# A change to a kernel

A Trainium2 kernel in Tile for eight cores. Each change is traced through the code before it is run; then its result is given, and at the end why.

## The inputs

From the reference program:

~~~python
D_MODEL = 1024
BATCH = 1
SEQ = 512
DEPTH = 1
HEAD_DIM = 64
D_MIX = D_MODEL
NSA_WIDTH = D_MIX // 2
NSA_HEADS = NSA_WIDTH // HEAD_DIM
NSA_KV_HEADS = 2
NSA_GQA = NSA_HEADS // NSA_KV_HEADS
KV_WIDTH = NSA_KV_HEADS * HEAD_DIM
CMP_BLOCK = 32
CMP_STRIDE = 16
CMP_HIDDEN = 2 * HEAD_DIM
SEL_BLOCK = 64
SEL_TOPK = 16
WINDOW = 512
Q_BLOCK = 64
N_BRANCH = 3
RWKV_WIDTH = D_MIX - NSA_WIDTH
RWKV_HEADS = RWKV_WIDTH // HEAD_DIM
DECAY_LORA = 64
AAA_LORA = 64
GATE_LORA = 128
D_FF = 4 * D_MODEL
RMS_EPS = 1e-6
GN_EPS = HEAD_DIM * 1e-5
NEG_BIG = -1e30
FORCED_SCORE = 1e6
NSA_SIZES = (NSA_WIDTH,) + (KV_WIDTH,) * 6 + (NSA_HEADS * N_BRANCH,)
RWKV_SIZES = (RWKV_WIDTH,) * 3 + (DECAY_LORA, AAA_LORA, GATE_LORA)
NSA_COLS = sum(NSA_SIZES)
RWKV_COLS = sum(RWKV_SIZES)
D_IN_PROJ = NSA_COLS + RWKV_COLS
kernel_name = 'hybrid_nsa_rwkv7_layer'
_first_inputs = setup_float32
_narrow_inputs = setup_float32
~~~

The reference program's inputs, by name, type and shape, before any split over the cores:

~~~text
x: bfloat16 [1, 512, 1024]
ln_mix_g: bfloat16 [1, 1024]
w_in: bfloat16 [1, 1024, 3096]
nsa_gate_b: bfloat16 [1, 24]
q_norm_g: bfloat16 [1, 64]
kc_norm_g: bfloat16 [1, 64]
ks_norm_g: bfloat16 [1, 64]
kw_norm_g: bfloat16 [1, 64]
cmp_k_pos: bfloat16 [1, 32, 64]
cmp_k_w1: bfloat16 [1, 2048, 128]
cmp_k_w2: bfloat16 [1, 128, 64]
cmp_v_pos: bfloat16 [1, 32, 64]
cmp_v_w1: bfloat16 [1, 2048, 128]
cmp_v_w2: bfloat16 [1, 128, 64]
rwkv_mu: bfloat16 [1, 1792]
rwkv_w0: bfloat16 [1, 512]
rwkv_w2: bfloat16 [1, 64, 512]
rwkv_a0: bfloat16 [1, 512]
rwkv_a2: bfloat16 [1, 64, 512]
rwkv_g2: bfloat16 [1, 128, 512]
rwkv_k_k: bfloat16 [1, 512]
rwkv_k_a: bfloat16 [1, 512]
rwkv_r_k: bfloat16 [1, 8, 64]
rwkv_lnx_w: bfloat16 [1, 512]
rwkv_lnx_b: bfloat16 [1, 512]
w_out: bfloat16 [1, 1024, 1024]
ln_ffn_g: bfloat16 [1, 1024]
w_ff1: bfloat16 [1, 1024, 4096]
w_ff2: bfloat16 [1, 4096, 1024]
~~~

## The kernel

This version passes the check below. Parts that the changes do not touch are left out, as marked.

~~~python
import numpy as np
import ml_dtypes
import concourse.bass as bass
from concourse import mybir
F32 = mybir.dt.float32
BF = mybir.dt.bfloat16
AF = mybir.ActivationFunctionType
OP = mybir.AluOpType
AX = mybir.AxisListType
T = 512
D = 1024
C1 = -0.5 * float(np.exp(-0.5))
NEG = -1.0e30
EIGHT = ("core_a", "core_b", "hbm")
def input_shard_spec():
    return {
        "nsa_gate_b": (None, EIGHT),
        "rwkv_w0": (None, EIGHT),
        "rwkv_a0": (None, EIGHT),
        "rwkv_w2": (None, None, EIGHT),
        "rwkv_a2": (None, None, EIGHT),
        "rwkv_g2": (None, None, EIGHT),
# ... lines 23 to 30 left out
def _bf16_constants():
    i = np.arange(128)
    ident = np.eye(128)
    half = (i[:, None] // 64 == i[None, :] // 64).astype(np.float64)
    pairmean = half / 64.0
    pairones = half
    center = np.eye(128) - pairmean
    row, col = i[:, None], i[None, :]
    same = row // 16 == col // 16
# ... lines 40 to 44 left out
    parts = [ident, pairmean, pairones, center, up_blk, lo_blk, lo_off, up_strict, up_incl]
    return np.concatenate([np.asarray(p, np.float32) for p in parts], axis=1).astype(ml_dtypes.bfloat16)
def _alibi_tables():
    p = np.arange(128)[:, None]
    s = np.arange(512)[None, :] - 384
    n = np.arange(32)[None, None, :]
    t = np.arange(128)[:, None, None] + 128 * np.arange(4)[None, :, None]
    dc = t - (n * 16 + 31)
    ok = (dc >= 0) & (n < 31)
    full = np.zeros((8, 128, 512 + 128), np.float32)
    for h in range(8):
        m = 2.0 ** -(h + 1)
        full[h, :, :512] = np.where(p >= s, -m * (p - s), NEG)
        full[h, :, 512:] = np.where(ok, -m * dc, NEG).reshape(128, 128)
    return full, ok.astype(np.float32).reshape(128, 128).astype(ml_dtypes.bfloat16)
def kernel(tc, ins, outs):
    nc = tc.nc
# ... lines 62 to 75 left out
    ):
        def bank(tag, bufs, dt=F32, p=128, f=512):
            return ps.tile([p, f], dt, name=tag, tag=tag, bufs=bufs)
        def mm(**kw):
            return bank("mm", 4, **kw)
        def cb(**kw):
            return bank("cb", 4, **kw)
        cst = keep.tile([128, 1152], BF, name="cst")
        tab = keep.tile([128, 640], F32, name="tab")
        valid = keep.tile([128, 4, 32], BF, name="valid")
# ... lines 86 to 93 left out
        wo = keep.tile([128, 8, 1024], BF, name="wo")
        f1 = keep.tile([128, 8, 2048], BF, name="f1")
        f2 = keep.tile([128, 16, 1024], BF, name="f2")
        xres = keep.tile([128, 1024], BF, name="xres")
        mine = keep.tile([128, 2, 4, 128], BF, name="mine")
        va = keep.tile([128, 8], F32, name="va")
        vec = keep.tile([128, 46], F32, name="vec")
        eps = keep.tile([128, 4], F32, name="eps")
        zer = keep.tile([128, 128], BF, name="zer")
        nc.gpsimd.memset(zer[:], 0.0)
        onesb = keep.tile([128, 4], BF, name="onesb")
        nc.gpsimd.memset(onesb[:], 1.0)
        onesf = keep.tile([128, 64], F32, name="onesf")
# ... lines 107 to 113 left out
        warm = sb.tile([128, 512], BF, name="warm", tag="sqy")
        nc.gpsimd.memset(warm[:], 0.5)
        xt_ = [pr.tile([128, 1024], BF, name="x", tag="x", bufs=4) for _ in range(4)]
        xd = ins["x"][0].rearrange("(t p) d -> p t d", p=128)
        gbc = pr.tile([128, 1024], BF, name="gbc")
        wi = ins["w_in"][0].rearrange("(k p) c -> p k c", p=128)
        w_lo = pr.tile([128, 8, 128], BF, name="w_lo")
        w_xg = pr.tile([128, 8, 128], BF, name="w_xg")
        w_kq = pr.tile([128, 8, 2, 64], BF, name="w_kq")
        w_vr = pr.tile([128, 8, 2, 64], BF, name="w_vr")
        w_ks = sb.tile([128, 8, 2, 64], BF, name="w_ks")
        w_kv = sb.tile([128, 8, 2, 64], BF, name="w_kv")
        w_tm = sb.tile([128, 8, 131], BF, name="w_tm")
        R0 = 1304
        ra = pr.tile([8, 128], BF, name="ra")
        rb_ = sb.tile([46, 128], BF, name="rb")
# ... lines 130 to 152 left out
        w2d = sb.tile([128, 2, 64], BF, name="w2d")
        nc.gpsimd.dma_start(out=w2d[0:64, 0, :], in_=ins["rwkv_w2"][0])
        nc.gpsimd.dma_start(out=w2d[64:128, 0, :], in_=ins["rwkv_a2"][0])
        g2 = sb.tile([128, 64], BF, name="g2")
# ... lines 157 to 162 left out
        cw1 = sb.tile([128, 2, 16, 128], BF, name="cw1")
        cw2 = sb.tile([128, 2, 64], BF, name="cw2")
# ... lines 165 to 169 left out
        gb = sb.tile([128, 3], BF, name="gb")
# ... lines 171 to 180 left out
        ss = sb.tile([128, 4], F32, name="ss")
        rsd = sb.tile([128, 4], F32, name="rsd")
        xT = sb.tile([128, 8, 512], BF, name="xT")
        junk = pr.tile([128, 1024], BF, name="junk", bufs=1)
        ENG = mybir.EngineType
        b13 = []
        def proj_tiles2(p, parts, toks):
            for o, ws in parts:
                for t in toks:
                    i = t % 2
                    for k in range(8):
                        for p0, w in ws:
                            m = w.shape[-1]
                            nc.tensor.matmul(p[p0 : p0 + m, o + i * 128 : o + i * 128 + 128], lhsT=w[:, k, :], rhs=xT[:, k, t * 128 : t * 128 + 128], start=(k == 0), stop=(k == 7))
        def proj13(hf, toks):
            proj_tiles2(b13[hf], ((0, [(0, w_lo)]), (256, [(0, w_kq[:].rearrange("p k a c -> p k (a c)"))])), toks)
# ... lines 197 to 199 left out
        for _ in range(14):
            nc.tensor.matmul(pwm[:], lhsT=warm[:, 0:128], rhs=warm[:], start=True, stop=True)
        for t in range(4):
            nc.scalar.activation(junk[:], xt_[t][:], AF.Square, accum_out=ss[:, t : t + 1])
            nc.gpsimd.tensor_scalar(out=ss[:, t : t + 1], in0=ss[:, t : t + 1], scalar1=1.0 / D, scalar2=1e-6, op0=OP.mult, op1=OP.add)
            last_pow = nc.gpsimd.tensor_tensor(out=rsd[:, t : t + 1], in0=ss[:, t : t + 1], in1=eps[:, 2:3], op=OP.pow)
            nc.vector.scalar_tensor_tensor(out=xt_[t][:], in0=xt_[t][:], scalar=rsd[:, t : t + 1], in1=gbc[:], op0=OP.mult, op1=OP.mult)
        nc.gpsimd.tensor_copy(w2d[:, 1, :], w2d[:, 0, :])
        b13.append(mm())
        b13.append(mm())
        for t in range(4):
            pt = cb(dt=BF, f=1024)
# ... lines 212 to 226 left out
        omu = keep.tile([128, 4], F32, name="omu")
        nc.vector.tensor_scalar(out=omu[:], in0=va[:, 0:4], scalar1=-1.0, scalar2=1.0, op0=OP.mult, op1=OP.add)
        gs = keep.tile([128, 4], F32, name="gs")
        nc.gpsimd.memset(gs[0:64, 0:2], 0.5)
        nc.vector.tensor_scalar(out=gs[64:128, 0:1], in0=va[64:128, 5:6], scalar1=0.5, scalar2=None, op0=OP.mult)
        nc.vector.tensor_scalar(out=gs[64:128, 1:2], in0=va[64:128, 5:6], scalar1=-0.5, scalar2=1.0, op0=OP.mult, op1=OP.add)
        hb = keep.tile([128, 2], F32, name="hb")
        nc.vector.tensor_scalar(out=hb[:], in0=va[:, 6:8], scalar1=0.5, scalar2=None, op0=OP.mult)
# ... lines 235 to 238 left out
        def rdma(**kw):
            i1 = nc.gpsimd.dma_start(**kw)
            tc.add_manual_dep(i1.ins, last_pow.ins.name, nosync(), reason="after the norms")
# ... lines 242 to 251 left out
        for nm, pool in (("z3", pr), ("z4", pr), ("z1", sb), ("z2", sb)):
            zs[nm] = pool.tile([128, 512], F32, name=nm)
        bnd = pr.tile([128, 4], F32, name="bnd")
        def shift_mix(p, n0, n, rows, j, nm, prev=None):
            z = zs[nm][rows]
            nc.scalar.activation(z[:, n0 : n0 + n], p, AF.Identity, scale=omu[rows, j : j + 1])
            nc.vector.scalar_tensor_tensor(out=z[:, n0 + 1 : n0 + n], in0=p[:, 0 : n - 1], scalar=va[rows, j : j + 1], in1=z[:, n0 + 1 : n0 + n], op0=OP.mult, op1=OP.add)
            if prev is not None:
                nc.vector.scalar_tensor_tensor(out=z[:, n0 : n0 + 1], in0=prev, scalar=va[rows, j : j + 1], in1=z[:, n0 : n0 + 1], op0=OP.mult, op1=OP.add)
            return z[:, n0 : n0 + n]
        f32t = lambda nm, p=128, pool=pr: pool.tile([p, 512], F32, name=nm)
        lo = pr.tile([128, 512], BF, name="lo")
        thw, tha, e2, ea = (f32t(n) for n in ("thw", "tha", "e2", "ea"))
        gf, tg_ = tha, zs["z4"]
        sg = sb.tile([128, 512], BF, name="sg")
        ones = pr.tile([128, 256], F32, name="ones")
        nc.gpsimd.memset(ones[:], 1.0)
        Ls = pr.tile([128, 513], F32, name="Ls")
        nc.gpsimd.memset(Ls[:, 0:1], 0.0)
        wst = sb.tile([64, 4], F32, name="wst")
        sqk = pr.tile([128, 512], BF, name="sqk")
        ssk = pr.tile([128, 4], F32, name="ssk")
        rsk = pr.tile([128, 4], F32, name="rsk")
        bk = sb.tile([128, 4, 128], BF, name="bk")
        ar = sb.tile([128, 4, 2, 128], BF, name="ar")
        vb = pr.tile([128, 512], BF, name="vb")
        vt = sb.tile([128, 4, 64], BF, name="vt")
        bkt = sb.tile([128, 4, 128], BF, name="bkt")
        tanhs = []
        c4 = lambda ap: ap.rearrange("p (c t) -> p c t", t=128)
        def window(ap, n):
            return bass.AP(tensor=ap.tensor, offset=ap.offset, ap=[list(ap.ap[0]), [128, 2], [1, n]])
        d1 = pr.tile([128, 4, 129], F32, name="d1")
        qf = sb.tile([128, 512], F32, name="qf")
        def head_a(hf):
# ... lines 287 to 293 left out
            z3 = shift_mix(pb_[:, 0:256], s, 256, slice(0, 128), 2, "z3", bnd[:, 0:1] if hf else None)
            tanhs.append(nc.scalar.activation(lo[0:64, hs], z3[0:64], AF.Tanh))
            nc.vector.tensor_copy(lo[64:128, hs], z3[64:128])
            z1 = shift_mix(pb_[0:64, 256:512], s, 256, slice(0, 64), 0, "z1", bnd[0:64, 1:2] if hf else None)
            nc.scalar.activation(sqk[0:64, hs], z1, AF.Square, scale=va[0:64, 4:5])
            nc.gpsimd.tensor_copy(zs["z1"][64:128, hs], z1)
            pwa, pab = cb(), cb()
            nc.tensor.matmul(pwa[:, 0:256], lhsT=w2d[0:64].rearrange("p a c -> p (a c)"), rhs=lo[0:64, hs], start=True, stop=True)
            nc.tensor.matmul(pab[:, 0:256], lhsT=w2d[64:128].rearrange("p a c -> p (a c)"), rhs=lo[64:128, hs], start=True, stop=True)
            tanhs.append(nc.scalar.activation(thw[:, hs], pwa[:, 0:256], AF.Tanh, scale=0.5, bias=hb[:, 0:1]))
            tanhs.append(nc.scalar.activation(tha[:, hs], pab[:, 0:256], AF.Tanh, scale=0.5, bias=hb[:, 1:2]))
        def head_a2(hf):
            s = 256 * hf
            cs = slice(2 * hf, 2 * hf + 2)
            psk = cb()
            for i in range(2):
                nc.tensor.matmul(psk[:, i : i + 1], lhsT=sqk[0:64, s + i * 128 : s + i * 128 + 128], rhs=pairones[0:64, 0:1], start=True, stop=True)
            nc.vector.tensor_scalar(out=ssk[:, cs], in0=psk[:, 0:2], scalar1=1e-24, scalar2=None, op0=OP.max)
            nc.gpsimd.tensor_tensor(out=rsk[:, cs], in0=ssk[:, cs], in1=eps[:, 2:4], op=OP.pow)
        prks = {}
        def head_b1(hf):
            s = 256 * hf
            hs = slice(s, s + 256)
            cs = slice(2 * hf, 2 * hf + 2)
            z1 = zs["z1"][:, hs]
            dg = pr.tile([128, 2, 128], F32, name="dg", bufs=2)
            nc.vector.tensor_tensor(out=dg[:], in0=ident.unsqueeze(1).broadcast_to([128, 2, 128]), in1=rsk[:, cs].unsqueeze(2).broadcast_to([128, 2, 128]), op=OP.mult)
            prk = cb()
            nc.tensor.matmul(prk[0:64, 0:256], lhsT=onesf[:], rhs=dg[:].rearrange("p a t -> p (a t)"), start=True, stop=True)
            prks[hf] = prk
        def head_b2(hf):
# ... lines 325 to 328 left out
            prk = prks[hf]
            nc.vector.tensor_tensor_scan(out=Ls[:, 1 + s : 257 + s], data0=thw[:, hs], data1=ones[:], initial=Ls[:, s : s + 1] if hf else 0.0, op0=OP.add, op1=OP.add)
            mid = c4(Ls[:, 1 + s : 257 + s])[:, :, 63:64]
            nc.vector.tensor_tensor(out=d1[:, cs, :], in0=window(Ls[:, s : s + 257], 129), in1=mid.broadcast_to([128, 2, 129]), op=OP.subtract)
            nc.scalar.activation(e2[:, hs], d1[:, cs, 1:129], AF.Exp, scale=-C1)
            nc.scalar.activation(ea[0:64, hs], d1[0:64, cs, 0:128], AF.Exp, scale=C1)
            nc.scalar.activation(ea[64:128, hs], d1[64:128, cs, 1:129], AF.Exp, scale=C1)
            nc.gpsimd.tensor_scalar(out=gf[:, hs], in0=tha[:, hs], scalar1=gs[:, 0:1], scalar2=gs[:, 1:2], op0=OP.mult, op1=OP.add)
            nc.vector.tensor_tensor(out=gf[:, hs], in0=gf[:, hs], in1=e2[:, hs], op=OP.mult)
            nc.vector.scalar_tensor_tensor(out=z1[0:64], in0=z1[0:64], scalar=va[0:64, 4:5], in1=prk[0:64, 0:256], op0=OP.mult, op1=OP.mult)
# ... lines 339 to 341 left out
        def r_part(hf):
            s = 256 * hf
            hs = slice(s, s + 256)
            cs = slice(2 * hf, 2 * hf + 2)
            z2 = zs["z2"][:, hs]
            nc.vector.tensor_tensor(out=ar[64:128, cs, 1, :], in0=c4(z2[64:128]), in1=c4(ea[64:128, hs]), op=OP.mult)
            nc.scalar.copy(ar[0:64, cs, 1, :], ar[64:128, cs, 1, :])
        i64 = ident[0:64, 0:64]
        v2 = lambda ap: ap.rearrange("p (c a) -> p c a", c=2)
        def evac(dst, src, eng):
            if eng == 0:
                nc.vector.tensor_copy(dst, src)
            else:
                nc.scalar.copy(dst, src)
# ... lines 356 to 358 left out
        def tl(name, *shape):
            tag = {"ee20": "q40", "ee21": "q41", "ee40": "q80", "ee41": "q81", "ee0": "q20", "ee1": "q21", "xa10": "s10", "xa11": "s11", "xa20": "s20", "xa21": "s21", "xa30": "s30", "xa31": "s31"}.get(name, name)
            return md.tile([128, *shape], BF, name=name, tag=tag)
        sqn = {"q2": 0, "q4": 1, "q8": 0, "ee2": 0, "ee4": 1}
        def squares(h, src, name, want=(0, 1)):
            dst = tl(name + str(h.i), 2, 2, 128)
            p = cb()
            for i in range(2):
                for a in want:
                    nc.tensor.matmul(p[:, i * 256 + a * 128 : i * 256 + a * 128 + 128], lhsT=src(i, 1 - a), rhs=src(i, a), start=True, stop=True)
            pv_ = p[:].rearrange("p (c a t) -> p c a t", c=2, a=2)
            if len(want) == 2:
                evac(dst[:], pv_, (sqn[name] + h.i + 1) % 2)
            else:
                evac(dst[:, :, want[0], :], pv_[:, :, want[0], :], (sqn[name] + h.i + 1) % 2)
            return dst
        def apply(h, lhs, rhs, name, add=True):
            dst = tl(name + str(h.i), 2, 128)
            p = cb()
            for i in range(2):
                o = p[:, i * 128 : i * 128 + 128]
                nc.tensor.matmul(o, lhsT=lhs(i), rhs=rhs[:, i], start=True, stop=True)
            pv_ = p[:, 0:256].rearrange("p (c t) -> p c t", c=2)
            if add:
                nc.vector.tensor_tensor(out=dst[:], in0=pv_, in1=rhs[:], op=OP.add)
            else:
                nc.vector.tensor_copy(dst[:], pv_)
            return dst
        def s_pre(h):
            pt = cb()
            for i in range(2):
                c = 2 * h.i + i
                nc.tensor.matmul(pt[:, 128 + i * 128 : 256 + i * 128], lhsT=bk[:, c, :], rhs=ident, start=True, stop=True)
                nc.tensor.matmul(pt[:, i * 64 : i * 64 + 64], lhsT=vb[0:64, c * 128 : c * 128 + 128], rhs=center[0:64, 0:64], start=True, stop=True)
            cs = slice(2 * h.i, 2 * h.i + 2)
            nc.scalar.copy(vt[:, cs], v2(pt[:, 0:128]))
            nc.scalar.copy(bkt[:, cs], v2(pt[:, 128:384]))
        def s_mats(h):
            h.dd, h.oo, h.ak, h.rk, h.rb = (tl(n + str(h.i), 2, k * 128) for n, k in (("dd", 2), ("oo", 1), ("ak", 1), ("rk", 1), ("rb", 1)))
            pA = cb()
            for i in range(2):
                c = 2 * h.i + i
                nc.tensor.matmul(pA[:, i * 128 : i * 128 + 128], lhsT=bk[0:64, c], rhs=ar[0:64, c, 0], start=True, stop=True)
                nc.tensor.matmul(pA[:, 256 + i * 128 : 384 + i * 128], lhsT=ar[0:64, c, 0], rhs=bk[0:64, c], start=True, stop=True)
            nc.vector.tensor_tensor(out=h.dd[:].rearrange("p a (c t) -> p a c t", c=2), in0=pA[:].rearrange("p (a c t) -> p a c t", a=2, c=2), in1=m_dd.rearrange("p (a t) -> p a t", a=2).unsqueeze(2).broadcast_to([128, 2, 2, 128]), op=OP.mult)
            nc.scalar.copy(h.oo[:], v2(pA[:, 256:512]))
            nc.gpsimd.tensor_tensor(out=h.oo[:], in0=h.oo[:], in1=m_off.unsqueeze(1).broadcast_to([128, 2, 128]), op=OP.mult)
        def s_mats2(h):
            pB, pC = cb(), cb()
            for i in range(2):
                c = 2 * h.i + i
                nc.tensor.matmul(pB[:, i * 256 : i * 256 + 256], lhsT=bk[64:128, c], rhs=ar[64:128, c].rearrange("p a t -> p (a t)"), start=True, stop=True)
                nc.tensor.matmul(pC[:, i * 128 : i * 128 + 128], lhsT=bk[0:64, c], rhs=ar[0:64, c, 1], start=True, stop=True)
            raw = md.tile([128, 3, 2, 128], BF, name="raw", bufs=2)
            nc.scalar.copy(raw[:, 0:2], pB[:].rearrange("p (c a t) -> p a c t", c=2, a=2))
            nc.scalar.copy(raw[:, 2], v2(pC[:, 0:256]))
            bc = lambda m: m.unsqueeze(1).broadcast_to([128, 2, 128])
            nc.gpsimd.tensor_tensor(out=h.ak[:], in0=raw[:, 0], in1=bc(m_us), op=OP.mult)
            nc.gpsimd.tensor_tensor(out=h.rb[:], in0=raw[:, 2], in1=bc(m_ui), op=OP.mult)
            nc.gpsimd.tensor_tensor(out=h.rk[:], in0=raw[:, 1], in1=bc(m_ui), op=OP.mult)
        def s_q2(h):
            h.q2 = squares(h, lambda i, a: h.dd[:, 1 - a, i * 128 : i * 128 + 128], "q2")
            h.s1 = tl("s1" + str(h.i), 2, 128)
            nc.gpsimd.tensor_tensor(out=h.s1[:], in0=v2(h.dd[:, 0]), in1=ident.unsqueeze(1).broadcast_to([128, 2, 128]), op=OP.add)
        def s_xr(h):
            h.xr = tl("xr" + str(h.i), 2, 128)
            p = cb()
            for i in range(2):
                c = 2 * h.i + i
                nc.tensor.matmul(p[:, i * 128 : i * 128 + 64], lhsT=ar[0:64, c, 0], rhs=i64, start=True, stop=True)
                nc.tensor.matmul(p[:, i * 128 + 64 : i * 128 + 128], lhsT=h.ak[:, i], rhs=vt[:, c], start=True, stop=True)
            nc.scalar.copy(h.xr[:], v2(p[:, 0:256]))
        def s_q4(h):
            h.q4 = squares(h, lambda i, a: h.q2[:, i, a], "q4")
            h.s2 = apply(h, lambda i: h.q2[:, i, 0], h.s1, "s2")
        def s_q8(h):
            h.q8 = squares(h, lambda i, a: h.q4[:, i, a], "q8", want=(0,))
            h.s3 = apply(h, lambda i: h.q4[:, i, 0], h.s2, "s3")
        def s_s4(h):
            h.s4 = apply(h, lambda i: h.q8[:, i, 0], h.s3, "s4")
        def s_ee(h):
            h.ee = tl("ee" + str(h.i), 2, 2, 128)
            p = cb()
            for i in range(2):
                nc.tensor.matmul(p[:, i * 256 : i * 256 + 128], lhsT=h.s4[:, i], rhs=h.oo[:, i], start=True, stop=True)
                nc.tensor.matmul(p[:, i * 256 + 128 : i * 256 + 256], lhsT=h.oo[:, i], rhs=h.s4[:, i], start=True, stop=True)
            evac(h.ee[:], p[:].rearrange("p (c a t) -> p c a t", c=2, a=2), h.i)
            h.x1 = apply(h, lambda i: h.s4[:, i], h.xr, "xa1", add=False)
        def s_ee2(h):
            h.ee2 = squares(h, lambda i, a: h.ee[:, i, a], "ee2")
            h.x2 = apply(h, lambda i: h.ee[:, i, 1], h.x1, "xa2")
        def s_ee4(h):
            h.ee4 = squares(h, lambda i, a: h.ee2[:, i, a], "ee4", want=(1,))
            h.x3 = apply(h, lambda i: h.ee2[:, i, 1], h.x2, "xa3")
        def s_xf(h):
            h.xf = apply(h, lambda i: h.ee4[:, i, 1], h.x3, "xa4")
        qt = md.tile([64, 4, 128], BF, name="qt")
        hw = md.tile([64, 3, 64], F32, name="hw")
        gt = md.tile([64, 2, 64], BF, name="gt")
        ms = md.tile([64, 4, 64], BF, name="ms")
        def s_state(h):
            cset = (0, 1) if h.i == 0 else (2,)
            pG = cb()
            for n_, c in enumerate(cset):
                i = c - 2 * h.i
                o = pG[0:64, n_ * 64 : n_ * 64 + 64]
                nc.tensor.matmul(o, lhsT=bkt[:, c, 0:64], rhs=h.xf[:, i, 64:128], start=True, stop=False)
                nc.tensor.matmul(o, lhsT=bkt[:, c, 64:128], rhs=vt[:, c], start=False, stop=True)
                if c > 0:
                    o = pG[0:64, 128:192]
                    nc.tensor.matmul(o, lhsT=h.xf[:, i, 0:64], rhs=bkt[:, c, 0:64], start=True, stop=False)
                    nc.tensor.matmul(o, lhsT=i64, rhs=i64, start=False, stop=True)
            nc.scalar.copy(gt[:, h.i], pG[0:64, 128:192])
            n = len(cset)
            c0 = cset[0]
            nc.vector.tensor_tensor(out=hw[:, c0 : c0 + n], in0=pG[0:64, 0 : n * 64].rearrange("p (c v) -> p c v", c=n), in1=wst[:, c0 : c0 + n].unsqueeze(2).broadcast_to([64, n, 64]), op=OP.mult)
            if h.i == 0:
                nc.vector.tensor_copy(ms[:, 1], hw[:, 0])
            pQ = cb()
            for i in range(2):
                c = 2 * h.i + i
                o = pQ[0:64, i * 128 : i * 128 + 128]
                nc.tensor.matmul(o, lhsT=h.xf[:, i, 0:64], rhs=h.rb[:, i], start=True, stop=False)
                nc.tensor.matmul(o, lhsT=i64, rhs=ar[0:64, c, 1], start=False, stop=True)
            nc.scalar.copy(qt[:, 2 * h.i : 2 * h.i + 2], v2(pQ[0:64, 0:256]))
        def s_state2(h):
            c = 1 + h.i
            pm = cb()
            nc.tensor.matmul(pm[0:64, 0:64], lhsT=gt[:, c - 1], rhs=ms[:, c], start=True, stop=True)
            nc.vector.scalar_tensor_tensor(out=ms[:, c + 1], in0=pm[0:64, 0:64], scalar=wst[:, c : c + 1], in1=hw[:, c], op0=OP.mult, op1=OP.add)
        gg = md.tile([64, 512], F32, name="gg", tag="w_ks")
        gw = md.tile([64, 512], F32, name="gw", tag="gbc")
        rk = md.tile([128, 512], BF, name="rk", tag="vb")
        bv = md.tile([64, 512], F32, name="bv", tag="e2")
        sqy = md.tile([128, 512], BF, name="sqy", tag="sqy")
        rsy = md.tile([64, 512], F32, name="rsy", tag="junk")
        z2 = zs["z2"]
        def s_gate():
            pg = cb()
            nc.tensor.matmul(pg[0:64, :], lhsT=g2[:], rhs=sg[:], start=True, stop=True)
            nc.scalar.copy(gg[:], pg[0:64, :])
            nc.gpsimd.tensor_tensor(out=c4(rk[64:128]), in0=ar[64:128, :, 1, :], in1=bk[64:128], op=OP.mult)
            pb = cb()
            nc.tensor.matmul(pb[0:64, :], lhsT=rkm[64:128], rhs=rk[64:128], start=True, stop=True)
            nc.vector.tensor_tensor(out=bv[:], in0=pb[0:64, :], in1=z2[0:64], op=OP.mult)
            nc.gpsimd.tensor_scalar(out=bv[:], in0=bv[:], scalar1=vec[0:64, 1:2], scalar2=None, op0=OP.add)
            nc.gpsimd.tensor_tensor(out=bv[:], in0=bv[:], in1=gg[:], op=OP.mult)
            nc.gpsimd.tensor_scalar(out=gw[:], in0=gg[:], scalar1=vec[0:64, 0:1], scalar2=None, op0=OP.mult)
        def s_out(h):
            hs = slice(256 * h.i, 256 * h.i + 256)
            cs = slice(2 * h.i, 2 * h.i + 2)
            pY = cb()
            for i in range(2):
                c = 2 * h.i + i
                o = pY[0:64, i * 128 : i * 128 + 128]
                nc.tensor.matmul(o, lhsT=vt[:, c], rhs=h.rk[:, i], start=True, stop=False)
                nc.tensor.matmul(o, lhsT=h.xf[:, i, 64:128], rhs=h.rb[:, i], start=False, stop=(c == 0))
                if c > 0:
                    nc.tensor.matmul(o, lhsT=ms[:, c], rhs=qt[:, c], start=False, stop=True)
            nc.scalar.activation(sqy[0:64, hs], pY[0:64, 0:256], AF.Square)
            nc.vector.tensor_tensor(out=gw[:, hs], in0=pY[0:64, 0:256], in1=gw[:, hs], op=OP.mult)
        def s_out2(h):
            hs = slice(256 * h.i, 256 * h.i + 256)
            cs = slice(2 * h.i, 2 * h.i + 2)
            pvr = cb()
            nc.tensor.matmul(pvr[0:64, 0:256], lhsT=pairmean[0:64, 0:64], rhs=sqy[0:64, hs], start=True, stop=True)
            rsqrt_into(rsy[:, hs], pvr[0:64, 0:256], eps[0:64, 1:2])
            nc.vector.tensor_tensor(out=rsy[:, hs], in0=rsy[:, hs], in1=gw[:, hs], op=OP.mult)
            nc.vector.tensor_tensor(out=mine[64:128, 0, cs, :], in0=c4(rsy[:, hs]), in1=c4(bv[:, hs]), op=OP.add)
            nc.vector.tensor_copy(mine[64:128, 1, cs, :], mine[64:128, 0, cs, :])
        hv[0].i, hv[1].i = 0, 1
        h0, h1 = hv
        wv = lambda w: w[:].rearrange("p k a c -> p k (a c)")
        fillers = []
        def fill(n):
            for _ in range(n):
                if fillers:
                    fillers.pop(0)()
        def drain_to(mark):
            while mark not in done and fillers:
                fillers.pop(0)()
        done = set()
        late = {}
        def rsqrt_into(dst, src, bias, scale=1.0):
            i1 = nc.scalar.activation(dst, src, AF.Ln, scale=scale, bias=bias)
            tc.add_manual_dep(i1.ins, pre.ins.name, nosync(), reason="table order")
            nc.scalar.activation(dst, dst, AF.Exp, scale=-0.5)
        def add_project(w, after, mark):
            box = []
            def step(k):
                if k == 0:
                    box.append(mm())
                p = box[0]
                nc.tensor.matmul(p[:], lhsT=w[:, k, :], rhs=xT[:, k, :], start=(k == 0), stop=(k == 7))
                if k == 7:
                    late[mark] = lambda: after(p)
                    done.add(mark)
            fillers.extend((lambda k=k: step(k)) for k in range(8))
        kf = sb.tile([128, 512], F32, name="kf", tag="z3")
        kcs = md.tile([128, 2, 8, 34], BF, name="kcs")
        vsw = sb.tile([128, 4, 128], BF, name="vsw")
        gl = sb.tile([128, 4, 3], F32, name="gl")
        def after_ks(p):
            nc.scalar.copy(kf[:], p[:])
        def after_vr(p):
            shift_mix(p[:], 0, 512, slice(0, 128), 1, "z2")
            nc.gpsimd.tensor_copy(vb[0:64, :], zs["z2"][0:64])
        def after_kv(p):
            for j in range(2):
                src = p[64 * j : 64 * j + 64].rearrange("p (n a u) -> p u a n", a=8, u=2)
                nc.scalar.copy(kcs[0:64, j, :, 1:33], src[:, 0])
                nc.vector.tensor_copy(kcs[64:128, j, :, 1:33], src[:, 1])
        def after_xg(p):
            shift_mix(p[:], 0, 512, slice(0, 128), 3, "z4")
            z4 = zs["z4"]
            nc.gpsimd.tensor_scalar(out=z4[:], in0=z4[:], scalar1=-1.0, scalar2=80.0, op0=OP.mult, op1=OP.min)
            nc.scalar.activation(z4[:], z4[:], AF.Exp)
            nc.scalar.activation(z4[:], z4[:], AF.Ln, bias=1.0)
            nc.scalar.activation(sg[:], z4[:], AF.Exp, scale=-1.0)
        def add_values():
            box = {}
            def step(t, k0):
                if t % 2 == 0 and k0 == 0:
                    box[t // 2] = mm()
                p = box[t // 2]
                o = p[:, (t % 2) * 131 : (t % 2) * 131 + 131]
                for k in (k0, k0 + 1):
                    nc.tensor.matmul(o, lhsT=xT[:, k, t * 128 : t * 128 + 128], rhs=w_tm[:, k, :], start=(k == 0), stop=(k == 7))
                if t % 2 and k0 == 6:
                    pv_ = p[:, 0:262].rearrange("p (t n) -> p t n", t=2)
                    ts_ = slice(t - 1, t + 1)
                    nc.scalar.copy(vsw[:, ts_], pv_[:, :, 0:128])
                    nc.vector.tensor_tensor(out=gl[:, ts_], in0=pv_[:, :, 128:131], in1=gb[:].unsqueeze(1).broadcast_to([128, 2, 3]), op=OP.add)
                    if t == 3:
                        nc.vector.tensor_scalar(out=gl[:], in0=gl[:], scalar1=-40.0, scalar2=None, op0=OP.max)
                        nc.scalar.activation(gl[:], gl[:], AF.Exp, scale=-1.0)
                        nc.vector.tensor_scalar(out=gl[:], in0=gl[:], scalar1=1.0, scalar2=None, op0=OP.add)
            fillers.extend((lambda t=t, k=k: step(t, k)) for t in range(4) for k in range(0, 8, 2))
        nrm = {}
        def norm_sq(p, rows, name):
            sq = sb.tile([128, 512], BF, name=name + "_sq", tag={"qn": "lo", "kn": "kn_sq"}[name])
            nc.gpsimd.tensor_tensor(out=sq[rows], in0=p[rows], in1=p[rows], op=OP.mult)
            nrm[name] = sq
        def head_norm(p, rows, gvec, name):
            sq = nrm[name]
            pm_ = mm()
            nc.tensor.matmul(pm_[rows], lhsT=pairmean[rows, rows], rhs=sq[rows], start=True, stop=True)
            rs = sb.tile([128, 512], F32, name=name + "_rs", tag={"qn": "w_kq", "kn": "w_lo"}[name])
            rsqrt_into(rs[rows], pm_[rows], eps[rows, 0:1])
            o = sb.tile([128, 512], BF, name=name)
            nc.vector.scalar_tensor_tensor(out=o[rows], in0=p[rows], scalar=gvec[rows], in1=rs[rows], op0=OP.mult, op1=OP.mult)
            return o
        U = [(3, 0), (3, 1), (2, 0), (2, 1), (1, 0), (1, 1), (0, 0), (0, 1)]
        hy = md.tile([128, 2, 31], F32, name="hy")
        hh = md.tile([128, 2, 31], BF, name="hh")
        vcm = md.tile([32, 64], BF, name="vcm")
        sqc = md.tile([64, 31], BF, name="sqc")
        rsc = md.tile([64, 31], F32, name="rsc")
        kcn = md.tile([64, 32], BF, name="kcn")
        hx = md.tile([128, 2, 31], F32, name="hx")
        hb2 = md.tile([128, 2], F32, name="hb2")
        cbx = {}
        def add_compress():
            def step(j, a0):
                if j == 0 and a0 == 0:
                    cbx["ph"] = mm()
                    nc.tensor.matmul(cbx["ph"][:, 0:66], lhsT=zer[:], rhs=cst[:, 0:66], start=True, stop=False)
                ph = cbx["ph"]
                for a in range(a0, a0 + 4):
                    u = 0 if a < 8 else 1
                    nc.tensor.matmul(ph[:, j * 33 + u : j * 33 + u + 32], lhsT=cw1[:, j, a, :], rhs=kcs[:, j, a % 8, 2 * u : 2 * u + 32], start=False, stop=(j == 1 and a == 15))
            fillers.extend((lambda j=j, a=a: step(j, a)) for j in range(2) for a in range(0, 16, 4))
        def compress_gelu():
            ph = cbx["ph"]
            phv = ph[:, 0:66].rearrange("p (j n) -> p j n", j=2)
            nc.scalar.copy(hb2[:], phv[:, :, 0])
            nc.vector.tensor_tensor(out=hb2[:], in0=phv[:, :, 32], in1=hb2[:], op=OP.add)
            nc.vector.tensor_tensor(out=hx[:], in0=phv[:, :, 1:32], in1=hb2[:].unsqueeze(2).broadcast_to([128, 2, 31]), op=OP.add)
            nc.vector.tensor_tensor(out=hy[:], in0=hx[:], in1=hx[:], op=OP.mult)
            nc.vector.tensor_scalar(out=hy[:], in0=hy[:], scalar1=0.044715, scalar2=1.0, op0=OP.mult, op1=OP.add)
            nc.vector.scalar_tensor_tensor(out=hy[:], in0=hy[:], scalar=-2.0 * float(np.sqrt(2.0 / np.pi)), in1=hx[:], op0=OP.mult, op1=OP.mult)
            nc.vector.tensor_scalar(out=hy[:], in0=hy[:], scalar1=60.0, scalar2=None, op0=OP.min)
            nc.scalar.activation(hy[:], hy[:], AF.Exp)
            nc.vector.tensor_scalar(out=hy[:], in0=hy[:], scalar1=1.0, scalar2=None, op0=OP.add)
            nc.vector.reciprocal(hy[:], hy[:])
            nc.vector.tensor_tensor(out=hh[:], in0=hx[:], in1=hy[:], op=OP.mult)
        def compress_b():
            ph = cbx["ph"]
            pk, pk2 = ph[:, 128:256], ph[:, 256:320]
            nc.tensor.matmul(pk[0:64, 0:31], lhsT=cw2[:, 0], rhs=hh[:, 0], start=True, stop=True)
            nc.tensor.matmul(pk[0:31, 64:128], lhsT=hh[:, 1], rhs=cw2[:, 1], start=True, stop=True)
            nc.scalar.copy(vcm[0:31], pk[0:31, 64:128])
            nc.scalar.activation(sqc[:], pk[0:64, 0:31], AF.Square)
        def compress_c():
            ph = cbx["ph"]
            pk, pk2 = ph[:, 128:256], ph[:, 256:320]
            nc.tensor.matmul(pk2[0:64, 0:31], lhsT=pairmean[0:64, 0:64], rhs=sqc[:], start=True, stop=True)
            rsqrt_into(rsc[:], pk2[0:64, 0:31], eps[0:64, 0:1])
            nc.gpsimd.memset(kcn[:], 0.0)
            nc.vector.scalar_tensor_tensor(out=kcn[:, 0:31], in0=pk[0:64, 0:31], scalar=vec[0:64, 5:6], in1=rsc[:], op0=OP.mult, op1=OP.mult)
        den = md.tile([128, 4, 3], F32, name="den")
        wg = md.tile([128, 4, 3], F32, name="wg")
        pOs = []
        def get_pO():
            if not pOs:
                pOs.append(mm())
                nc.tensor.matmul(pOs[0][:], lhsT=zer[:], rhs=cst[:, 0:512], start=True, stop=False)
            return pOs[0]
        def busy(n, stop=False):
            nc.tensor.matmul(get_pO()[64:128, 0:n], lhsT=zer[:, 0:64], rhs=cst[:, 0:n], start=False, stop=stop)
        pes = {}
        def unit_a(t, b):
            n = 128 * (t + 1)
            h0 = b * 64
            pS = mm()
            nc.tensor.matmul(pS[:, 0:n], lhsT=qn[h0 : h0 + 64, t * 128 : t * 128 + 128], rhs=kn[h0 : h0 + 64, 0:n], start=True, stop=True)
            sS = md.tile([128, 512], F32, name="sS", tag="x", bufs=4)
            nm = md.tile([128, 1], F32, name="nm", bufs=4)
            nc.vector.tensor_tensor_reduce(out=sS[:, 0:n], in0=pS[:, 0:n], in1=tab[:, 512 - n : 512], scale=-1.0, scalar=3.0e38, op0=OP.add, op1=OP.min, accum_out=nm[:])
            pe = md.tile([128, 512], BF, name="pe", bufs=4)
            wc = wg[:, t, b + 1 : b + 2]
            nc.scalar.activation(pe[:, 0:n], sS[:, 0:n], AF.Exp, scale=-1.0, bias=nm[:], accum_out=den[:, t, b + 1 : b + 2])
            nc.vector.tensor_tensor(out=wc, in0=den[:, t, b + 1 : b + 2], in1=gl[:, t, b + 1 : b + 2], op=OP.mult)
            nc.vector.reciprocal(wc, wc)
            nc.vector.tensor_scalar(out=pe[:, 0:n], in0=pe[:, 0:n], scalar1=wc, scalar2=None, op0=OP.mult)
            pes[(t, b)] = pe
        def unit_b(t, b):
            pe = pes[(t, b)]
            n = 128 * (t + 1)
            h0 = b * 64
            pT = cb(dt=BF, f=1024)
            for j in range(t + 1):
                nc.tensor.transpose(pT[:, j * 128 : j * 128 + 128], pe[:, j * 128 : j * 128 + 128], ident)
            pTs = md.tile([128, 512], BF, name="pTs", bufs=3)
            evac(pTs[:, 0:n], pT[:, 0:n], 1 - b)
            pes[(t, b)] = pTs
        def unit_c(t, b):
            h0 = b * 64
            pTs = pes[(t, b)]
            pO = get_pO()
            for j in range(t + 1):
                nc.tensor.matmul(pO[0:64, t * 128 : t * 128 + 128], lhsT=vsw[:, j, h0 : h0 + 64], rhs=pTs[:, j * 128 : j * 128 + 128], start=False, stop=((t, b) == U[-1]))
        def cmp_attn():
            psc = cb()
            for t in range(4):
                nc.tensor.matmul(psc[:, t * 32 : t * 32 + 32], lhsT=qn[0:64, t * 128 : t * 128 + 128], rhs=kcn[:], start=True, stop=True)
            sc = md.tile([128, 4, 32], F32, name="sc")
            nc.vector.tensor_tensor(out=sc[:], in0=psc[:, 0:128].rearrange("p (t n) -> p t n", t=4), in1=tab[:, 512:640].rearrange("p (t n) -> p t n", t=4), op=OP.add)
            mx = md.tile([128, 4], F32, name="mx")
            nc.vector.tensor_reduce(out=mx[:], in_=sc[:], axis=AX.X, op=OP.max)
            nc.vector.tensor_tensor(out=sc[:], in0=sc[:], in1=mx[:].unsqueeze(2).broadcast_to([128, 4, 32]), op=OP.subtract)
            nc.scalar.activation(sc[:], sc[:], AF.Exp)
            nc.vector.tensor_reduce(out=den[:, :, 0], in_=sc[:, :, 0:31], axis=AX.X, op=OP.add)
            nc.vector.tensor_tensor(out=wg[:, :, 0], in0=den[:, :, 0], in1=gl[:, :, 0], op=OP.mult)
            nc.vector.reciprocal(wg[:, :, 0], wg[:, :, 0])
            nc.vector.tensor_tensor(out=sc[:], in0=sc[:], in1=valid[:], op=OP.mult)
            pc = md.tile([128, 4, 32], BF, name="pc")
            nc.vector.tensor_tensor(out=pc[:], in0=sc[:], in1=wg[:, :, 0:1].broadcast_to([128, 4, 32]), op=OP.mult)
            cbx["pc"] = pc
        def cmp_attn2():
            pc = cbx["pc"]
            pct = cb(dt=BF, f=1024)
            for t in range(4):
                nc.tensor.transpose(pct[0:32, t * 128 : t * 128 + 128], pc[:, t, :], ident)
            pcs = md.tile([128, 512], BF, name="pcs", tag="sqk")
            nc.scalar.copy(pcs[0:32], pct[0:32, 0:512])
            cbx["pcs"] = pcs
        def cmp_attn3():
            pcs = cbx["pcs"]
            pO = get_pO()
            for t in range(4):
                nc.tensor.matmul(pO[0:64, t * 128 : t * 128 + 128], lhsT=vcm[0:31], rhs=pcs[0:31, t * 128 : t * 128 + 128], start=False, stop=False)
        pe_region = tc.manual_schedule(engines={ENG.PE})
        pe_region.__enter__()
        upper, full = slice(64, 128), slice(0, 128)
        head_a(0)
        add_project(wv(w_ks), after_ks, "ks")
        add_project(wv(w_vr), after_vr, "vr")
        add_project(wv(w_kv), after_kv, "kv")
        add_values()
        add_project(w_xg[:], after_xg, "xg")
        fill(4)
        head_a2(0)
        fill(2)
        head_a(1)
        fill(3)
        head_b1(0)
        head_b2(0)
        fill(2)
        head_a2(1)
        pre = nc.scalar.preload_act_table_set("natural_log_exp_and_others")
        for ti in tanhs:
            tc.add_manual_dep(pre.ins, ti.ins.name, nosync(), reason="table order")
        fill(5)
        head_b1(1)
        head_b2(1)
        late["ks"]()
        for hf in range(2):
            nc.scalar.copy(qf[64:128, 256 * hf : 256 * hf + 256], b13[hf][64:128, 256:512])
        s_mats(h0)
        norm_sq(kf, full, "kn")
        norm_sq(qf, upper, "qn")
        late["vr"]()
        fill(4)
        s_q2(h0)
        fill(2)
        pv = mm(dt=BF, f=64)
        nc.tensor.transpose(pv[:, 0:46], rb_[:], ident[0:46, 0:46])
        nc.scalar.copy(vec[:], pv[:, 0:46])
        pv4 = vec[:, 14:46].rearrange("p (j u a) -> p u j a", j=2, u=2)
        nc.gpsimd.tensor_copy(kcs[:, :, :, 0], pv4[:, 0])
        nc.gpsimd.tensor_copy(kcs[:, :, :, 33], pv4[:, 1])
        gq = keep.tile([128, 1], F32, name="gq")
        nc.gpsimd.tensor_scalar(out=gq[:], in0=vec[:, 3:4], scalar1=0.125, scalar2=None, op0=OP.mult)
        rkm = keep.tile([128, 64], BF, name="rkm")
        nc.gpsimd.tensor_copy(rkm[:], vec[:, 2:3].broadcast_to([128, 64]))
        s_mats(h1)
        fill(2)
        kn = head_norm(kf, full, vec[:, 4:5], "kn")
        r_part(0)
        r_part(1)
        s_q4(h0)
        fill(2)
        drain_to("kv")
        late["kv"]()
        s_q2(h1)
        qn = head_norm(qf, upper, gq[:, 0:1], "qn")
        nc.gpsimd.tensor_copy(qn[0:64], qn[64:128])
        fill(2)
        s_pre(h0)
        s_q8(h0)
        fill(3)
        s_q4(h1)
        fill(3)
        s_mats2(h0)
        s_s4(h0)
        drain_to("xg")
        add_compress()
        pipe = [("a", 0), ("a", 1), ("a", 2)]
        for u in range(8):
            pipe.append(("b", u))
            if u + 3 < 8:
                pipe.append(("a", u + 3))
            pipe.append(("c", u))
        def att(n=1):
            for _ in range(n):
                if pipe:
                    k, u = pipe.pop(0)
                    {"a": unit_a, "b": unit_b, "c": unit_c}[k](*U[u])
        s_q8(h1)
        att()
        s_pre(h1)
        fill(2)
        s_xr(h0)
        s_mats2(h1)
        s_ee(h0)
        fill(2)
        att()
        s_s4(h1)
        s_xr(h1)
        fill(2)
        s_ee2(h0)
        att()
        fill(2)
        s_ee(h1)
        late["xg"]()
        att()
        compress_gelu()
        s_ee4(h0)
        att(2)
        s_ee2(h1)
        att()
        s_xf(h0)
        att()
        compress_b()
        att()
        for c in range(3):
            a, b = Ls[0:64, c * 128 + 64 : c * 128 + 65], Ls[0:64, c * 128 + 192 : c * 128 + 193]
            nc.vector.tensor_tensor(out=wst[:, c : c + 1], in0=b, in1=a, op=OP.subtract)
        nc.scalar.activation(wst[:, 0:3], wst[:, 0:3], AF.Exp, scale=C1)
        s_ee4(h1)
        att()
        s_state(h0)
        compress_c()
        att(2)
        s_xf(h1)
        s_state2(h0)
        s_gate()
        att(2)
        s_state(h1)
        cmp_attn()
        att()
        s_out(h0)
        s_state2(h1)
        att()
        s_out2(h0)
        s_out(h1)
        cmp_attn2()
        att(2)
        s_out2(h1)
        cmp_attn3()
        busy(512, True)
        att(22)
        pe_region.__exit__(None, None, None)
        pO = pOs[0]
        nc.scalar.copy(mine[0:64, 0], c4(pO[0:64, :]))
        nc.vector.tensor_copy(mine[0:64, 1], c4(pO[0:64, :]))
        front_cm.__exit__(None, None, None)
        with tc.sbuf_pool(name="late", bufs=1, reuse_waits="tile") as lt:
            yr = lt.tile([128, 8, 128], BF, name="yr")
            with tc.collective(replica_groups=G8, shared_outs=[yr[:]], sems=1) as cc:
                (recv,) = cc.sems
                n = cc.remote_dma_broadcast_einops(yr[:], mine[:].rearrange("p a b t -> p (a b) t"), remote_sem=recv, rearrange="R p S f -> S p R f")
                cc.wait_inc(recv, n, acquire=[yr[:]])
            x1t = lt.tile([128, 8, 128], BF, name="x1t")
            x1b = lt.tile([128, 8, 128], BF, name="x1b")
            sqx = lt.tile([128, 8, 128], BF, name="sqx")
            x1h = lt.tile([128, 1024], F32, name="x1h")
            sx = lt.tile([128, 4], F32, name="sx")
            for h in range(2):
                p = mm()
                for m in range(4):
                    ms_ = slice((4 * h + m) * 128, (4 * h + m) * 128 + 128)
                    o = p[:, m * 128 : m * 128 + 128]
                    for r in range(8):
                        nc.tensor.matmul(o, lhsT=wo[:, r, ms_], rhs=yr[:, r, :], start=(r == 0), stop=False)
                    nc.tensor.matmul(o, lhsT=xres[:, ms_], rhs=ident, start=False, stop=True)
                m4 = slice(4 * h, 4 * h + 4)
                nc.vector.tensor_tensor(out=x1t[:, m4], in0=c4(p[:]), in1=vec[:, 6 + 4 * h : 10 + 4 * h].unsqueeze(2).broadcast_to([128, 4, 128]), op=OP.mult)
                nc.scalar.copy(x1b[:, m4], c4(p[:]))
                nc.scalar.activation(sqx[:, m4], c4(p[:]), AF.Square)
            hid = lt.tile([128, 16, 128], BF, name="hid")
            for m4 in range(4):
                p = mm()
                for m in range(4):
                    for k in range(8):
                        c0 = (m4 * 4 + m) * 128
                        nc.tensor.matmul(p[:, m * 128 : m * 128 + 128], lhsT=f1[:, k, c0 : c0 + 128], rhs=x1t[:, k, :], start=(k == 0), stop=(k == 7))
                rl = lt.tile([128, 512], F32, name="rl", bufs=2)
                nc.scalar.activation(rl[:], p[:], AF.Relu)
                nc.vector.tensor_tensor(out=hid[:, m4 * 4 : m4 * 4 + 4, :], in0=c4(rl[:]), in1=c4(p[:]), op=OP.mult)
                if m4 == 0:
# ... lines 901 to 905 left out
                    for k in range(8):
                        nc.tensor.matmul(pss[:, 0:1], lhsT=sqx[:, k, :], rhs=onesb[:, 0:1], start=(k == 0), stop=(k == 7))
                    nc.vector.tensor_scalar(out=sx[:, 1:2], in0=pss[:, 0:1], scalar1=1.0 / D, scalar2=1e-6, op0=OP.mult, op1=OP.add)
                    nc.vector.reciprocal(sx[:, 2:3], sx[:, 1:2])
            NP, W = 4, 256
            part = lt.tile([128, NP, W], BF, name="part")
            every = lt.tile([128, NP, 8, W], BF, name="every")
            fin = lt.tile([128, NP, 4, W], BF, name="fin")
            outv = out[0].rearrange("(g p) d -> p g d", p=128)
            for h in range(NP):
                p = mm()
                hs = slice(h * W, h * W + W)
                for k in range(16):
                    nc.tensor.matmul(p[:, 0:W], lhsT=hid[:, k, :], rhs=f2[:, k, hs], start=(k == 0), stop=(k == 15))
                nc.vector.scalar_tensor_tensor(out=part[:, h, :], in0=p[:, 0:W], scalar=sx[:, 2:3], in1=x1h[:, hs], op0=OP.mult, op1=OP.add)
                with tc.collective(replica_groups=G8, shared_outs=[every[:, h]], sems=1) as cc:
                    (recv,) = cc.sems
                    n = cc.remote_dma_broadcast_einops(every[:, h], part[:, h], remote_sem=recv, repeat="R p f -> S p R f")
                    cc.wait_inc(recv, n, acquire=[every[:, h]])
                ev = every[:, h].rearrange("p (a g) f -> p g a f", a=2)
                nc.vector.tensor_tensor(out=fin[:, h], in0=ev[:, :, 0, :], in1=ev[:, :, 1, :], op=OP.add)
                nc.sync.dma_start(out=outv[:, :, hs], in_=fin[:, h])
~~~

## The check

Each version is built for the chip and then run in the instruction-level simulator with its race detector on. The run must end, and the outputs must be finite and agree with the reference within bounds. A version can fail by a data race, a semaphore race, a deadlock, NaN or inf, wrong values, a read of memory that it has not written, or a refusal by the build. The simulator fills memory that was never written with NaN and refuses most reads of bytes that still belong to an earlier tile. Tile gives a tile its slot at its first write; tiles of one tag take their slots in the order in which the code first writes them, while other ready work may be reordered; a deadlock over slots is found when the kernel is built.

## Change 1, to the kernel above

~~~diff
--- before.py
+++ after.py
@@ -590,6 +590,7 @@
                     nc.scalar.copy(vsw[:, ts_], pv_[:, :, 0:128])
                     nc.vector.tensor_tensor(out=gl[:, ts_], in0=pv_[:, :, 128:131], in1=gb[:].unsqueeze(1).broadcast_to([128, 2, 3]), op=OP.add)
                     if t == 3:
+                        done.add('vals')
                         nc.vector.tensor_scalar(out=gl[:], in0=gl[:], scalar1=-40.0, scalar2=None, op0=OP.max)
                         nc.scalar.activation(gl[:], gl[:], AF.Exp, scale=-1.0)
                         nc.vector.tensor_scalar(out=gl[:], in0=gl[:], scalar1=1.0, scalar2=None, op0=OP.add)
@@ -634,12 +635,13 @@
             nc.scalar.copy(hb2[:], phv[:, :, 0])
             nc.vector.tensor_tensor(out=hb2[:], in0=phv[:, :, 32], in1=hb2[:], op=OP.add)
             nc.vector.tensor_tensor(out=hx[:], in0=phv[:, :, 1:32], in1=hb2[:].unsqueeze(2).broadcast_to([128, 2, 31]), op=OP.add)
-            nc.vector.tensor_tensor(out=hy[:], in0=hx[:], in1=hx[:], op=OP.mult)
-            nc.vector.tensor_scalar(out=hy[:], in0=hy[:], scalar1=0.044715, scalar2=1.0, op0=OP.mult, op1=OP.add)
-            nc.vector.scalar_tensor_tensor(out=hy[:], in0=hy[:], scalar=-2.0 * float(np.sqrt(2.0 / np.pi)), in1=hx[:], op0=OP.mult, op1=OP.mult)
-            nc.vector.tensor_scalar(out=hy[:], in0=hy[:], scalar1=60.0, scalar2=None, op0=OP.min)
-            nc.scalar.activation(hy[:], hy[:], AF.Exp)
-            nc.vector.tensor_scalar(out=hy[:], in0=hy[:], scalar1=1.0, scalar2=None, op0=OP.add)
+            gelu_c = 2.0 * float(np.sqrt(2.0 / np.pi))
+            nc.gpsimd.tensor_tensor(out=hy[:], in0=hx[:], in1=hx[:], op=OP.mult)
+            nc.gpsimd.tensor_scalar(out=hy[:], in0=hy[:], scalar1=0.044715, scalar2=1.0, op0=OP.mult, op1=OP.add)
+            nc.gpsimd.tensor_tensor(out=hy[:], in0=hy[:], in1=hx[:], op=OP.mult)
+            nc.gpsimd.tensor_scalar(out=hy[:], in0=hy[:], scalar1=-60.0 / gelu_c, scalar2=None, op0=OP.max)
+            nc.scalar.activation(hy[:], hy[:], AF.Exp, scale=-gelu_c)
+            nc.gpsimd.tensor_scalar(out=hy[:], in0=hy[:], scalar1=1.0, scalar2=None, op0=OP.add)
             nc.vector.reciprocal(hy[:], hy[:])
             nc.vector.tensor_tensor(out=hh[:], in0=hx[:], in1=hy[:], op=OP.mult)
         def compress_b():
@@ -697,7 +699,7 @@
             pTs = pes[(t, b)]
             pO = get_pO()
             for j in range(t + 1):
-                nc.tensor.matmul(pO[0:64, t * 128 : t * 128 + 128], lhsT=vsw[:, j, h0 : h0 + 64], rhs=pTs[:, j * 128 : j * 128 + 128], start=False, stop=((t, b) == U[-1]))
+                nc.tensor.matmul(pO[0:64, t * 128 : t * 128 + 128], lhsT=vsw[:, j, h0 : h0 + 64], rhs=pTs[:, j * 128 : j * 128 + 128], start=False, stop=False)
         def cmp_attn():
             psc = cb()
             for t in range(4):
@@ -727,7 +729,18 @@
             pcs = cbx["pcs"]
             pO = get_pO()
             for t in range(4):
-                nc.tensor.matmul(pO[0:64, t * 128 : t * 128 + 128], lhsT=vcm[0:31], rhs=pcs[0:31, t * 128 : t * 128 + 128], start=False, stop=False)
+                nc.tensor.matmul(pO[0:64, t * 128 : t * 128 + 128], lhsT=vcm[0:31], rhs=pcs[0:31, t * 128 : t * 128 + 128], start=False, stop=(t == 3))
+        pipe = [("a", 0), ("a", 1), ("a", 2)]
+        for u in range(8):
+            pipe.append(("b", u))
+            if u + 3 < 8:
+                pipe.append(("a", u + 3))
+            pipe.append(("c", u))
+        def att(n=1):
+            for _ in range(n):
+                if pipe:
+                    k, u = pipe.pop(0)
+                    {"a": unit_a, "b": unit_b, "c": unit_c}[k](*U[u])
         pe_region = tc.manual_schedule(engines={ENG.PE})
         pe_region.__enter__()
         upper, full = slice(64, 128), slice(0, 128)
@@ -791,20 +804,12 @@
         s_q4(h1)
         fill(3)
         s_mats2(h0)
+        drain_to('vals')
+        att()
         s_s4(h0)
         drain_to("xg")
+        late["xg"]()
         add_compress()
-        pipe = [("a", 0), ("a", 1), ("a", 2)]
-        for u in range(8):
-            pipe.append(("b", u))
-            if u + 3 < 8:
-                pipe.append(("a", u + 3))
-            pipe.append(("c", u))
-        def att(n=1):
-            for _ in range(n):
-                if pipe:
-                    k, u = pipe.pop(0)
-                    {"a": unit_a, "b": unit_b, "c": unit_c}[k](*U[u])
         s_q8(h1)
         att()
         s_pre(h1)
@@ -817,48 +822,47 @@
         s_s4(h1)
         s_xr(h1)
         fill(2)
+        att()
         s_ee2(h0)
         att()
         fill(2)
         s_ee(h1)
-        late["xg"]()
         att()
         compress_gelu()
         s_ee4(h0)
         att(2)
         s_ee2(h1)
-        att()
+        att(2)
         s_xf(h0)
-        att()
-        compress_b()
-        att()
+        att(2)
         for c in range(3):
             a, b = Ls[0:64, c * 128 + 64 : c * 128 + 65], Ls[0:64, c * 128 + 192 : c * 128 + 193]
             nc.vector.tensor_tensor(out=wst[:, c : c + 1], in0=b, in1=a, op=OP.subtract)
         nc.scalar.activation(wst[:, 0:3], wst[:, 0:3], AF.Exp, scale=C1)
         s_ee4(h1)
-        att()
+        compress_b()
+        att(2)
         s_state(h0)
-        compress_c()
         att(2)
         s_xf(h1)
         s_state2(h0)
+        compress_c()
         s_gate()
         att(2)
         s_state(h1)
-        cmp_attn()
         att()
         s_out(h0)
         s_state2(h1)
+        cmp_attn()
         att()
         s_out2(h0)
         s_out(h1)
+        att(3)
+        s_out2(h1)
         cmp_attn2()
-        att(2)
-        s_out2(h1)
+        att(22)
         cmp_attn3()
         busy(512, True)
-        att(22)
         pe_region.__exit__(None, None, None)
         pO = pOs[0]
         nc.scalar.copy(mine[0:64, 0], c4(pO[0:64, :]))
~~~

### Trace

1. The hunks, in order.
 - `add_values`: adds the mark `'vals'` to `done` at t == 3.
 - `compress_gelu`: five operations on `hy` move to GpSimd, the factor moves into the Exp `scale`, and `min 60` becomes `max -60/gelu_c`.
 - `unit_c`: `stop` becomes False. `cmp_attn3`: `stop=(t == 3)`. Both write `pO`, one `mm` bank.
 - `pipe` and `att` are defined earlier.
 - `drain_to('vals')` and one `att()` are put before `s_s4(h0)`; `late["xg"]()` moves up to just after `drain_to("xg")`.
 - The calls of `att`, `compress_b`, `compress_c`, `cmp_attn`, `cmp_attn2` and `cmp_attn3` are re-spaced; `att(22)` now precedes `cmp_attn3` and `busy(512, True)`. Tags touched include `mm`, `cb`, `x`, `pe`, `pTs`.

2. The filler count. The queue holds ks 8, vr 8, kv 8, values 16, xg 8, which is 48. The fills 4+2+3+2+5 take 16 before `late["ks"]()`, so ks and vr are complete. Then 4, 2 and 2 reach 24 (kv complete), and 2, 2, 3, 3 reach 34. `drain_to('vals')` pops values steps 35 to 40. Step 40 is t=3, k0=6; the guard `if t % 2 and k0 == 6` followed by `if t == 3` runs there, so `done` receives the mark and the loop stops with xg's 8 steps left. `done` is created before any step runs. The mark is set before the three `gl` operations are issued, but in the same Python call, so they precede the following `att()` in the trace.

3. Does the earlier `unit_a(3, 0)` read anything unwritten? It reads `qn[0:64]`, `kn`, `tab`, `gl` and `wg`. `kn = head_norm(...)` and `qn = head_norm(...)` come earlier, as does `nc.gpsimd.tensor_copy(qn[0:64], qn[64:128])`. All of `gl`, including the final `+ 1.0`, is issued by filler 40. `wg` is written by the unit itself before `reciprocal`. `den[:, t, b+1]` is written by the Exp's `accum_out`. Every operand has a writer in front of it. `pipe`, `U` and the unit functions exist before the first call.

4. The pipe, by hand. Its 24 entries are a0 a1 a2 b0 a3 c0 b1 a4 c1 b2 a5 c2 b3 a6 c3 b4 a7 c4 b5 c5 b6 c6 b7 c7. Six single calls before `compress_gelu` end at c0. The three pairs up to `s_xf(h0)` give b1 a4, c1 b2, a5 c2. Then come b3 a6 after `compress_b`, c3 b4 after `s_state(h0)`, a7 c4 after `s_gate`, b5, c5, then `att(3)` gives b6 c6 b7, and `att(22)` gives c7. All 24 run, and c7 precedes `cmp_attn3`.

5. Can the `mm` slots (4) lock up in the fixed PE order? At a0 the recent holders are the `qn` norm bank, the two values banks and the new pS. The norm bank is freed by its Ln, the values banks by a scalar copy and a vector add, none of which needs later PE work. xg then takes a bank; `late["xg"]()` now follows at once, and its two `shift_mix` reads free it without a later matmul. Later `ph` stays held up to `compress_c` and `pO` to the end, which leaves two banks for pS. Each pS is freed by one `tensor_tensor_reduce`. The longest stretch, a3 to a7, therefore always has a bank that vector work returns. No wait points forward.

6. The other ring tags. `sS` shares tag `x` with 4 buffers; the old `xt_` tiles feed the projections long before a0. `pe` has 4 buffers: a4's write needs pe0 released, and its last reader is b0's transpose, ahead of a4. a7 needs pe3, read by b3, also ahead. `pTs` has 3 buffers: b3 needs pTs0, read in c0. `cb` tiles are evacuated inside the function that makes them, and `psc` and `pct` likewise. The order of first writes stays consistent.

7. Is `ph` complete at `compress_gelu`? After `add_compress()` its 8 steps are taken by four `fill(2)` calls: after `s_pre(h1)`, after `s_ee(h0)`, after `s_xr(h1)`, and after `s_ee2(h0)` with its `att()`. That makes 8, so `cbx["ph"]` exists and all 128 columns-wide products are in. Correcting that wording: what is accumulated is the 66 columns `ph[:, 0:66]`.

8. GpSimd legality and value. `hx` and `hy` are F32 SBUF tiles; `phv` in PSUM is still read only by scalar and vector. The PSUM page of the Trainium skill bars GpSimd from PSUM, and no moved operation has such an operand. The GPSIMD page warns that consecutive Pool instructions are no barrier where another core's partitions are read; here each operation reads the partitions it writes, all 128, with no partition shift. Value: hy = x(1 + 0.044715x²), clamped below at -60/c, then Exp(-c·hy), so the exponent is at most 60. The old code had the same product clamped at 60. At large positive x the Exp tends to 0 and `hh` to x. The result is finite and equal up to rounding.

9. Does the new spacing break the compression chain? `compress_b` reads `hh` after the gelu and writes `vcm`, `sqc` and `ph` columns 128 on. `compress_c` follows `s_state2(h0)` and writes `kcn`. `cmp_attn` comes after `s_state2(h1)` and reads `kcn`, `gl` and `qn`. `cmp_attn2` and `cmp_attn3` then read `pc`, `pcs` and `vcm[0:31]`, each written earlier. Does the `start=True` in `compress_b` and `compress_c` disturb the bank? The PSUM page says it clears bits, not data, and nothing accumulates there afterwards; the pk values survive for `compress_c`.

10. The accumulator `pO`. The first `get_pO()` writes zero over 128 × 512 with `start=True`, so all the bits are set, and it is reached in c0. Every later matmul, c0 to c7 and the four of `cmp_attn3`, has `start=False`, so it adds whatever the order. Is a missing stop harmful? The same page says `last_mm` has no effect on the hardware. The last write to `pO[0:64]`, at t == 3, carries stop, and `busy(512, True)` carries it for 64:128. Before, only columns 0 to 127 of 0:64 received one, followed by the same full-width read, so the printed pattern does not require a stop per column. The `mine` copies come after the region and depend on these writes.

11. The earlier `late["xg"]()` writes `z4` and `sg`. `s_gate` reads `sg` later. `tg_` also names `z4`, and its uses, if any, lie in left-out lines of the head functions, all issued earlier, so Tile orders them as accesses of one tile. Its Exp and Ln follow the preload in the trace.

12. Weighing. The riskiest new access is the early `unit_a` reading `gl`; `drain_to('vals')`, popping through step 40, closes it. The slot order also holds through the earlier `late["xg"]()`. What is left is the unseen detail of the stop tracking. The forecast is a pass.

Verdict before the run: it passes the check (chance of passing: 88 in 100).

### Result

The version passed the check.

## Why change 1 passed

A near version read memory that it had not written, or went out of bounds:

~~~text
concourse.bass_interp.WorkerFailure: Worker process crashed during simulation: 1 (exit code 1), 2 (exit code 1), 3 (exit code 1), 4 (exit code 1), 5 (exit code 1), 6 (exit code 1), 7 (exit code 1), 8 (exit code 1)
Worker 1 raised RuntimeError: Attempt to read data for sbuf tensor gl_404 (id: 84) accessed memory that's uninitialized
(The other workers' errors are in this exception's `raised`, and on stderr.)
~~~

From that version to this one:

~~~diff
--- before.py
+++ after.py
@@ -591,4 +591,5 @@
                     nc.vector.tensor_tensor(out=gl[:, ts_], in0=pv_[:, :, 128:131], in1=gb[:].unsqueeze(1).broadcast_to([128, 2, 3]), op=OP.add)
                     if t == 3:
+                        done.add('vals')
                         nc.vector.tensor_scalar(out=gl[:], in0=gl[:], scalar1=-40.0, scalar2=None, op0=OP.max)
                         nc.scalar.activation(gl[:], gl[:], AF.Exp, scale=-1.0)
@@ -804,4 +805,5 @@
         fill(3)
         s_mats2(h0)
+        drain_to('vals')
         att()
         s_s4(h0)
~~~

The easiest place to break is the `att()` moved ahead of `s_s4(h0)`. It starts `unit_a(3, 0)`, which reads `gl[:, 3, 1:2]`.

The deciding rule comes from the code. A filler writes its tile only when it is popped, and Tile orders a read after writers already traced. It cannot supply a writer issued later.

Before that call the fixed fills pop 34 of 48 steps. Steps 25 to 40 belong to `add_values()`, so only t = 0, t = 1 and half of t = 2 have run. The add that first writes `gl[:, 2:4]` belongs to step 40, under `if t % 2 and k0 == 6`. `drain_to('vals')` pops through step 40, so that add and the three whole-tile operations on `gl` come before `att()`. `done.add('vals')` stops the drain there, with xg's 8 steps left.

The near version lacks both lines. Its message, "sbuf tensor gl_404 ... uninitialized", fits a read of the t = 3 slice. The message names no instruction, but the `wc` product of the early `unit_a(3, 0)` is the only printed read of `gl` issued before step 40.

The drain is the decisive line. Without the mark alone it would empty the queue, still past step 40 (not run). In the kernel before the change, `drain_to("xg")` stood ahead of every `att()` and emptied all 48 steps.

On a chip. No chip run of this version is shown, and a pass in the simulator leaves that open.

The trace in hindsight. The forecast was right. Step 2 decided it: its recount of 34 steps before the drain, and step 40 as the one that sets the mark, both hold. Step 3 then names a writer for every operand it lists except `tab`, whose load lies in left-out lines. The 24 pipe entries of step 4 and the 8 compression steps of step 7 recount correctly; only the third pair of step 4, a5 c2, comes after `s_xf(h0)` and not before it, which leaves the order as given.

Step 6 is false in "`cb` tiles are evacuated inside the function that makes them": `prk` is made in `head_b1` and read in `head_b2`. The change does not touch that pair.

Step 6's claim about the last use of `xt_` and step 11's about `tg_` rest partly on left-out lines. The pass settles the doubt of step 10 about `stop` only at t == 3, and the slot order of steps 5 and 6.

To carry over. When a consumer is moved earlier among work popped from a filler queue, count the pops before its new place and check that every step holding a write it needs of the slice it reads, not only the first, has already been issued.
